# A change to a kernel

A Trainium2 kernel in Tile. Each change is traced through the code before it is run; then its result is given, and at the end why.

## The inputs

From the reference program:

~~~python
D_MODEL = 1024
BATCH = 1
SEQ = 1024
DEPTH = 2
CTX_LEN = 256
GRID_W = 64
N_MIXERS = 3
EPS = 1e-6
D_FF = 4 * D_MODEL
ATTN_HEADS = 8
ATTN_HD = D_MODEL // ATTN_HEADS // 2
ATTN_VD = 2 * ATTN_HD
QK_COLS = ATTN_HEADS * 2 * ATTN_HD
V_COLS = ATTN_HEADS * ATTN_VD
Q_BLOCK = 128
ROPE_BASE = 10000.0
S5_GROUP = 16
S5_GROUPS = D_MODEL // S5_GROUP
S5_STATE = 64
S5_CHUNK = 128
LRU_BW = 256
LRU_WIDTH = ((4 * D_MODEL // 3 + LRU_BW - 1) // LRU_BW) * LRU_BW
LRU_BLOCKS = LRU_WIDTH // LRU_BW
LRU_C = 8.0
CONV_W = 4
CONV_LEFT = 2
kernel_name = "hybrid_diffattn_s5_rglru_ctxprefix"
~~~

The reference program's inputs, by name, type and shape:

~~~text
x: float32 [1, 1024, 1024]
c: float32 [1, 1024]
ctx: float32 [1, 256, 1024]
c_ctx: float32 [1024]
ada_w: float32 [2, 1024, 6144]
ada_b: float32 [2, 6144]
norm_g: float32 [2, 4, 1024]
mlp_w1: float32 [2, 1024, 4096]
mlp_w2: float32 [2, 4096, 1024]
attn_w_qkv: float32 [1, 1024, 3072]
attn_w_o: float32 [1, 1024, 1024]
attn_lambda: float32 [1, 4, 64]
attn_subln: float32 [1, 128]
s5_a_re: float32 [1, 2, 64, 64]
s5_a_im: float32 [1, 2, 64, 64]
s5_b_re: float32 [1, 2, 64, 64, 16]
s5_b_im: float32 [1, 2, 64, 64, 16]
s5_c_re: float32 [1, 2, 64, 16, 64]
s5_c_im: float32 [1, 2, 64, 16, 64]
s5_log_dt: float32 [1, 2, 64]
s5_d: float32 [1, 1024]
s5_w_glu: float32 [1, 1024, 2048]
lru_w_in: float32 [0, 1024, 3072]
lru_conv_w: float32 [0, 4, 1536]
lru_conv_b: float32 [0, 1536]
lru_w_gate: float32 [0, 2, 2, 6, 256, 256]
lru_b_gate: float32 [0, 2, 2, 1536]
lru_a_param: float32 [0, 2, 1536]
lru_w_out: float32 [0, 1536, 1024]
~~~

## The kernel

This version passes the check below. Parts that the changes do not touch are left out, as marked.

~~~python
import numpy as np
import concourse.bass as bass
import concourse.tile as tile
from concourse import mybir
F32 = mybir.dt.float32
F32R = mybir.dt.float32r
I32 = mybir.dt.int32
AF = mybir.ActivationFunctionType
ALU = mybir.AluOpType
AX = mybir.AxisListType
KB = 256
EPS = 1e-6
# ... lines 13 to 52 left out
class Prog:
# ... lines 54 to 66 left out
    def fv(self, off, *dims):
        return self.view(self.F, off, dims)
    def rv(self, off, *dims):
        return self.view(self.R, off, dims)
    def hv(self, off, *dims):
        return self.view(self.H, off, dims)
    def wv(self, off, *dims):
        return self.view(self.W, off, dims)
# ... lines 75 to 87 left out
    def stages(self, fns, gap=None):
        at = max([self.epi_at] + [at + len(f) for at, f in self.epi]) if gap is None else self.epi_at
        self.epi.append((at, list(fns)))
        self.epi_at = at + (gap or 1)
    def advance(self, n=1000):
        while n and self.epi:
            i = min(range(len(self.epi)), key=lambda j: self.epi[j][0])
            at, fns = self.epi[i]
            self.note("epi")
            fns.pop(0)()
            self.epi[i] = (at + 1, fns)
            if not fns:
                self.epi.pop(i)
            n -= 1
    def mm3(self, out, ah, al, bh, bl, first, last):
# ... lines 103 to 105 left out
        mm(out, al, bh, start=False, stop=last)
# ... lines 107 to 123 left out
    def rms(self, src, junk, n=1024):
        nc = self.nc
        st = self.stat.next()
        nc.scalar.activation(junk, src, AF.Square, accum_out=st[:, 0:1])
# ... lines 128 to 130 left out
    def setup(self):
# ... lines 132 to 137 left out
        rows, rows2, rows3 = self.fv(0, 128), self.fv(0.5, 128)[0:96], self.fv(1, 128)[0:64]
# ... lines 139 to 147 left out
        self.dma(rows[0:8, :], I["c"].rearrange("o (k p) -> (o k) p", p=128))
        self.dma(rows[8:16, :], I["c_ctx"].rearrange("(k p) -> k p", p=128))
        b = self.misc.next()
        nc.tensor.transpose(b[:, 0:16], rows[0:16, :], self.ident[0:16, 0:16])
# ... lines 152 to 199 left out
    def ada_half(self, l, seg, half, acc):
        nc = self.nc
        self.note("ada")
        for kk in range(4):
            w = shaped(self.raw.next(), (2, 512))
            c0 = 1024 * seg + 512 * half
# ... lines 206 to 214 left out
        m = self.modc[:, l, seg, :, 4 * half : 4 * half + 4]
        nc.vector.tensor_tensor(m, acc[:, 0:128].rearrange("p (j r) -> p r j", j=4)[:, 0:2], m, ALU.add)
        if seg == 1:
            nc.vector.tensor_scalar(m, m, 1.0, None, ALU.add)
            nc.vector.tensor_tensor(m, m, bcast(self.ng[:, l, 0, 4 * half : 4 * half + 4], 1, 2), ALU.mult)
# ... lines 220 to 247 left out
    def hgroups(self):
        return [(self.hv(0, 8, 512), self.hv(16, 8, 512)),
                (self.hv(32, 8, 512), self.hv(48, 8, 512)),
                (self.hv(64, 8, 256), self.hv(72, 8, 256))]
    def to_feature(self, tiles, A, B, hi, lo, banks, tmps, k, eng=None):
# ... lines 253 to 255 left out
        for i, t in enumerate(tiles):
            nc.tensor.transpose(b[:, 128 * i : 128 * i + 128], t[:, 128 * k : 128 * k + 128], self.ident)
        t = tmps.next()[:, 0:n]
        nc.vector.tensor_scalar(t, b[:, 0:n], A[:, k : k + 1], B[:, k : k + 1], ALU.mult, ALU.add)
        self.split(hi[:, k, :], lo[:, k, :], t, eng or nc.gpsimd)
    PAIRS = ((0, 1), (2, 3), (4,))
    def v_norm(self, g):
        tiles = []
        self.note("xnorm")
        xs = [self.xs.next() for _ in self.PAIRS[g]]
        for pr, x in zip(self.PAIRS[g], xs):
            self.pair_dma((self.I["x"][0], self.I["ctx"][0]), pr, x)
        for x in xs:
            for sl in range(2):
                r = self.rms(x[:, sl], self.f0(4.5, 1024))
                self.nc.gpsimd.tensor_scalar(x[:, sl], x[:, sl], r, 1.0, ALU.mult, ALU.mult)
                tiles.append(x[:, sl])
        return tiles
    def phase_v(self):
        nc, I = self.nc, self.I
        self.xs = Ring([self.f0(8.5 + 8 * i, 2, 1024) for i in range(4)] + [self.fv(0, 2, 1024)])
        tmps = [Ring([v(o, 512), v(o + 2, 512)]) for v, o in ((self.fv, 0), (self.wv, 12), (self.wv, 12))]
        self.hT = self.hgroups()
        A, B = self.modc[:, 0, 1], self.modc[:, 0, 0]
# ... lines 280 to 296 left out
        def feature(g, k, eng=None):
            self.note("feat")
            m = 1 if g == 2 else 0
            self.to_feature(tiles[g], A[:, m], B[:, m], self.hT[g][0], self.hT[g][1], banks[g], tmps[g], k, eng)
# ... lines 301 to 313 left out
        for half in range(2):
            for seg in (1, 0):
                self.ada_half(0, seg, half, self.bank(5 if seg else 7))
            kk = range(2 * half, 2 * half + 2)
            weights(load(self.raw, 0, kk), kk, [nc.vector if half else nc.gpsimd] * 2)
        self.raw = Ring([self.wv(4 * i, 1024) for i in range(3)])
# ... lines 320 to 327 left out
        tiles.append(self.v_norm(1))
# ... lines 329 to 333 left out
        tiles.append(self.v_norm(2))
        raws = load(Ring([self.f0(32.5, 1024), self.f0(36.5, 1024)]), 1, (3, 2))
        tok = [(g, i) for g in range(3) for i in range(len(self.G_TILES[g]))]
        for nb in range(2):
            for n, (g, i) in enumerate(tok[4 * (1 - nb) :]):
# ... lines 339 to 361 left out
    def proj_weights(self, h, T):
# ... lines 363 to 366 left out
        def split(half):
            hi, lo = self.wr.next()
            self.split(hi, lo, raw[:, 4 * half : 4 * half + 4], self.nc.gpsimd)
# ... lines 370 to 439 left out
    def maxima(self, u, p, sm):
        ts = self.nc.vector.tensor_scalar
        if u == 0:
            for t in range(2):
                for c in range(2):
                    i = 512 * t + 256 * c
                    ts(p[c][:, 256 * t : 256 * t + 256], self.PS[:, i : i + 256], 1.0, None, ALU.mult, ALU.min,
                       accum_out=sm[:, 2 * t + c : 2 * t + c + 1])
        else:
            for c in range(2):
                ts(p[c], self.PS[:, 1280 * c : 1280 * c + 1280], 1.0, None, ALU.mult, ALU.min, accum_out=sm[:, c : c + 1])
    def exps(self, u, c, p, sm, s0, sn):
        nc = self.nc
        if u == 0:
            for t in range(2):
                x = p[c][:, 256 * t : 256 * t + 256]
                nc.scalar.activation(x, x, AF.Exp, bias=sm[:, 2 * t + c : 2 * t + c + 1], scale=-1.0,
                                     accum_out=(sn if c else s0)[:, t : t + 1])
        else:
            nc.scalar.activation(p[c], p[c], AF.Exp, bias=sm[:, c : c + 1], scale=-1.0,
                                 accum_out=sn[:, 0:1] if c else s0[:, u + 1 : u + 2])
# ... lines 461 to 498 left out
    def b_start(self):
        self.rq, self.rs, self.rc = self.fv(0, 512), self.fv(2, 512), self.fv(4, 512)
        self.cosT, self.sinT = self.wv(8, 1024), self.wv(12, 1024)
        self.raw = Ring([self.wv(0, 1024), self.wv(4, 1024)])
# ... lines 503 to 523 left out
    def phase_b(self):
# ... lines 525 to 530 left out
        self.raw = Ring([self.wv(0, 1024)])
# ... lines 532 to 553 left out
        def values(h, pair, n):
            V = loaded[h, "v"]
            last = 2 if pair == 0 else 10
            for kt in range(4 * n, min(4 * n + 4, last)):
                self.mm3(pb[:, 0:256], V[0][:, kt], V[1][:, kt], self.wT[0][:, kt], self.wT[1][:, kt],
                         kt == 0, kt == last - 1)
# ... lines 560 to 577 left out
        nob, nrb = self.wv(4, 256), self.wv(5, 256)
        nhi, nlo = self.wv(6, 256).bitcast(F32R), self.wv(7, 256).bitcast(F32R)
# ... lines 580 to 587 left out
        def norm_pair(h, pair):
            nc.vector.scalar_tensor_tensor(nob, nob, self.sg, nrb, ALU.mult, ALU.mult)
            self.split(nhi, nlo, nob, nc.gpsimd)
            for j, t in enumerate((nhi, nlo)):
                self.dma(self.on[h, j, :, 256 * pair : 256 * pair + 256], t.bitcast(F32))
        cols7 = ((2, 0), (0, 0), (0, 256), (1, 0), (1, 256))
        buf6 = [(nob, nrb), (self.wv(6, 256), self.wv(7, 256))]
# ... lines 595 to 623 left out
        wraw6 = [shaped(self.wv(x, 1024), (2, 512)) for x in (0, 8, 12)]
# ... lines 625 to 668 left out
        with self.manual():
            for n in range(72 + 5):
# ... lines 671 to 707 left out
                for f in todo7:
                    f.pop(0)()
                    if f:
                        run7.append(f)
# ... lines 712 to 754 left out
                if pv:
                    self.note("pairout")
                    pair_out(*pv)
                    sums.append((n + 1, lambda a=pv: pair_sums(*a)))
                    if pv[0] == 7 and pv[1] < 4:
                        tail.append((n + 1, pv[1]))
# ... lines 761 to 773 left out
                if front and u % 2 == 0:
                    todo.append((n + 2, h, pair))
# ... lines 776 to 790 left out
                if tail and tail[0][0] == n:
                    run7.append(list(norm7(tail.pop(0)[1])))
            run7.append(list(norm7(4)))
# ... lines 794 to 817 left out
    def s5_prep(self):
# ... lines 819 to 822 left out
        fv = self.f0
# ... lines 824 to 887 left out
        def to_cols(rows, T, c0, n):
            for i in range(0, n, 4):
                b = self.misc.next()
                m = min(4, n - i)
                for j in range(m):
                    nc.tensor.transpose(b[:, 128 * j : 128 * j + 128],
                                        rows[:, i + j].rearrange("p a b -> p (a b)"), self.ident)
# ... lines 895 to 920 left out
        half = lambda h: r1[:, :, h].rearrange("p c q -> p q c")
        tt(ta, br, crb, ALU.mult)
        tt(tb, bi, cib, ALU.mult)
        tt(half(0), ta, tb, ALU.subtract)
# ... lines 925 to 927 left out
        tt(half(1), ta, tb, ALU.add)
# ... lines 929 to 952 left out
        for j, p in enumerate((pr, pi)):
# ... lines 954 to 1012 left out
    def s5_toeplitz(self, o):
# ... lines 1014 to 1018 left out
        for q in range(4):
            k = self.fv(o + 0.25 + 2.25 * (q % 2), 2, 15, 16)
            f0 = self.fv(o + 4.75 + 0.25 * (q % 2), 2, 16)
            ys = slice(2 * q, 2 * q + 2)
            kk = k.rearrange("p y m c -> p y (m c)")
            self.dma(kk[:, :, 0:128], kv[1][:, ys])
            self.dma(kk[:, :, 128:240], kv[0][:, ys, 16:128])
            self.dma(f0, kv[0][:, ys, 0:16])
# ... lines 1027 to 1030 left out
            self.dma(self.ktd.rearrange("(y g) c n -> (g c) y n", g=8)[:, ys], kk)
# ... lines 1032 to 1037 left out
    def s5_phases(self, o):
        nc = self.nc
        g = nc.gpsimd.tensor_tensor
        B, P, P16 = (self.fv(x, *d).bitcast(I32) for x, d in ((o, (128, 16)), (o + 8, (128,)), (o + 8.5, (128,))))
# ... lines 1042 to 1052 left out
        fill(B, 16, P)
        g(P16, B[:, :, 8], B[:, :, 8], ALU.add)
        self.dma(self.ptd[:, 5 * KB : 13 * KB], B.rearrange("p a b -> p (a b)"))
        yield
        A = self.fv(o, 128, 10).bitcast(I32)
        fill(A, 10, P16)
        self.dma(self.ptd[:, 0 : 5 * KB], A.rearrange("p a b -> p (a b)"))
        yield
    def phase_c(self):
# ... lines 1062 to 1064 left out
        G = [self.fv(44, 1024), self.fv(48, 1024)]
        for m in range(2):
            self.row_bc(G[m], 0, 2, m)
        xs = Ring([self.wv(0, 1024), self.wv(4, 1024), self.fv(52, 1024)])
        self.raw = Ring([self.wv(8, 1024), self.wv(12, 1024)])
# ... lines 1070 to 1072 left out
        A, B = self.modc[:, 0, 4], self.modc[:, 0, 3]
# ... lines 1074 to 1076 left out
        def finish(g, i, y):
            m = 1 if g == 2 else 0
            x, r = xs.next(), [None, None]
            a, b = t[i][:, 0:512], t[i][:, 512:1024]
            def s0():
                self.tile_dma(x0, i, x)
                st = self.stat.next()
                nc.scalar.activation(b, y, AF.Square, accum_out=st[:, 1:2])
                nc.scalar.activation(b, a, AF.Square, accum_out=st[:, 0:1])
# ... lines 1086 to 1089 left out
            def s1():
                nc.vector.scalar_tensor_tensor(b, y, r[0], G[m][:, 512:1024], ALU.mult, ALU.mult)
                nc.vector.scalar_tensor_tensor(a, a, r[0], G[m][:, 0:512], ALU.mult, ALU.mult)
# ... lines 1093 to 1098 left out
            self.stages((s0, s1, s2, s3), 2)
        def feature(g, k):
            m = 1 if g == 2 else 0
            return lambda: self.to_feature([t[i] for i in self.G_TILES[g]], A[:, m], B[:, m], self.hT[g][0],
# ... lines 1103 to 1105 left out
        for nb in range(2):
# ... lines 1107 to 1115 left out
            for g in order:
# ... lines 1117 to 1128 left out
                if nb:
                    self.stages([feature(g, k) for k in range(8)])
        self.advance()
    def mlp(self, l, hT, hid, hid4, wr, yacc, tmps, plan, nbg, last, done):
# ... lines 1133 to 1147 left out
            self.split(h, lo, r, eng)
            return h, lo
        def up(hid, g, w, c):
            n = 128 * len(tiles[g])
            self.note(f"up{g}")
            b = mb.next()[:, 0:n]
            for k in range(8):
                self.mm3(b, w[0][:, k], w[1][:, k], hT[g][0][:, k], hT[g][1][:, k], k == 0, k == 7)
            def square():
                self.note("sq")
                t = tmps.next()[:, 0:n]
                nc.scalar.activation(t, b, AF.Relu)
                nc.vector.tensor_tensor(t, t, t, ALU.mult)
                self.split(hid[0][:, c : c + n], hid[1][:, c : c + n], t)
            return square
        def down(hid, i, c, w, first):
            y = yb.next()
            self.note(f"down{i}")
            tk = slice(c, c + 128)
            for nb in range(2):
                n = slice(512 * nb, 512 * nb + 512)
                for j, h in enumerate(hid):
                    self.mm3(y[:, n], h[0][:, tk], h[1][:, tk], w[j][0][:, n], w[j][1][:, n], j == 0, j == len(hid) - 1)
            if first:
                return lambda: nc.vector.tensor_copy(yacc[i], y)
            return lambda: nc.vector.tensor_tensor(yacc[i], y, yacc[i], ALU.add)
        for f, groups in plan:
            if f == 0 and groups == (1,):
                self.advance()
            wu = [load1(2 * f + j) for j in range(2)]
            wd = [load2(2 * f + j) for j in range(2)]
            for j in range(2):
                for g in groups:
                    up(hid[j], g, wu[j], 128 * tiles[g][0])()
                    self.advance(2)
                self.step(nbg)
            for g in groups:
                for i in tiles[g]:
                    down(hid, i, 128 * i, wd, f == 0)()
                    self.advance(2)
        if l == 0:
            self.drain()
            self.raw = Ring([self.fv(x, 1024) for x in (44, 48, 52)])
        for gs in last:
            wu = [load1(28 + j) for j in range(4)]
            for g in gs:
                for j in range(4):
                    up(hid4[g][j], g, wu[j], 0)()
                    self.advance(2)
            wd = [load2(28 + j) for j in range(4)]
            if l == 0 and 1 in gs:
                raws = [self.raw.next() for _ in range(3)]
                for k in range(3):
                    self.ada_load(raws[k], 1, 2, k)
            for g in sorted(gs):
                for i in tiles[g]:
                    down(hid4[g], i, 128 * (i - tiles[g][0]), wd, False)()
                    done(i)
                    self.advance(2)
        if l == 0:
            for k in range(8):
                self.note("ada")
                self.ada_product(raws[k % 3], k, self.bank(7))
                if k < 5:
                    self.ada_load(raws[k % 3], 1, 2, k + 3)
        self.advance()
    def mlp0(self):
        self.last = []
        hid = [(self.rv(10 * j, 1280), self.rv(5 + 10 * j, 1280)) for j in range(2)]
        wr = Ring([(self.rv(20 + 8 * i, 1024), self.rv(24 + 8 * i, 1024)) for i in range(4)])
        self.yacc = [self.fv(4 * i, 1024) for i in range(10)]
        tmps = Ring([self.fv(40, 512), self.fv(42, 512)])
        self.raw = Ring([self.wv(4 * (i ^ 2), 1024) for i in range(4)])
        acc = self.bank(3)
        self.bg += [self.ada(0, 5, acc), self.rows_out(0, acc)] + [self.ada(1, seg, acc) for seg in (0, 1, 3)] + [self.rows_out(1, acc), self.s5_matrices(44, acc),
                                                                  self.s5_toeplitz(44), self.s5_phases(44)]
        plan = [(0, (2, 0)), (1, (2, 0)), (0, (1,)), (1, (1,))] + [(f, (2, 0, 1)) for f in range(2, 14)]
        hid4 = [[(self.rv(4 * j, 512), self.rv(4 * j + 2, 512)) for j in range(4)]] * 2
        hid4.append([(v(x, 256), v(x + 1, 256)) for v, x in ((self.rv, 16), (self.rv, 18), (self.hv, 28), (self.hv, 30))])
        self.mlp(0, self.hT, hid, hid4, wr, self.yacc, tmps, plan, 6, ((0,), (2, 1)), self.mlp0_done)
# ... lines 1228 to 1241 stand in the diff
        return self.hv({7: 32, 8: 64, 9: 68}.get(i, 4 * i), 1024).bitcast(F32)
    def m0_pair(self, i, junk):
        nc = self.nc
        v, pool = nc.vector, nc.gpsimd
        G, A, B = self.m0rows
# ... lines 1247 to 1257 stand in the diff
            self.rsqrt_guess(r, var, tmp)
# ... lines 1259 to 1274 stand in the diff
        G, A, B = self.m0rows
        y, x, junk = self.yacc[i], self.m0x(i), self.PS[:, 1536:2048]
        st = self.tl.next()
        ms, half, var, r, tmp = (st[:, j : j + 1] for j in range(5))
        def squares(row):
            def run():
                for h in range(2):
                    nc.scalar.activation(junk, y[:, 512 * h : 512 * h + 512], AF.Square, accum_out=half if h else ms)
                pool.tensor_tensor(w, y, row, ALU.mult)
            return run
        def guess():
            v.tensor_tensor(ms, ms, half, ALU.add)
            v.tensor_scalar(var, ms, 1.0 / 1024, EPS, ALU.mult, ALU.add)
            self.rsqrt_guess(r, var, tmp)
        def residual():
            self.rsqrt_newton(r, var, tmp)
            v.scalar_tensor_tensor(y, w, r, x, ALU.mult, ALU.add)
        def modulate():
            self.rsqrt_newton(r, var, tmp)
            v.scalar_tensor_tensor(y, w, r, B, ALU.mult, ALU.add)
        return [squares(G), guess, residual, squares(A), guess, modulate]
    def rms2(self, src):
        nc = self.nc
        st = self.stat.next()
        for h in range(2):
            nc.scalar.activation(self.bank(3), src[:, 512 * h : 512 * h + 512], AF.Square, accum_out=st[:, h : h + 1])
        nc.vector.tensor_tensor(st[:, 0:1], st[:, 0:1], st[:, 1:2], ALU.add)
        nc.vector.tensor_scalar(st[:, 1:2], st[:, 0:1], 1.0 / 1024, EPS, ALU.mult, ALU.add)
        self.rsqrt(st[:, 2:3], st[:, 1:2], st[:, 3:4])
        return st[:, 2:3]
    def s5(self):
        nc = self.nc
        v, act, pool, mm = nc.vector, nc.scalar, nc.gpsimd, nc.tensor.matmul
        U = shaped(self.U[:, 0 : 64 * 192], (64, 192))
        ggs = [self.view(self.U, 48, (8, 8, 16)), self.fv(38, 8, 8, 16)]
        u = self.fv(36, 4, 8, 16)
        r8 = self.r8
        At, Bt = self.fv(42.5, 128, 10).bitcast(I32), self.fv(47.5, 128, 16).bitcast(I32)
        A0, B0 = self.hv(36, 2, 4, 10).bitcast(I32), self.hv(37, 2, 4, 16).bitcast(I32)
        phs = [(self.fv(x, 4, 160), self.fv(x + 2.5, 4, 160)) for x in (0, 24.5, 7.5)]
        ts = [[(self.fv(x, 4, 160), self.fv((29.5, 20)[d], 4, 160)) for x in ((5, 12.5), (15, 17.5))[d]] for d in range(2)]
        cs = [[(self.fv(x, 4, 128), self.fv(y, 4, 128)) for x, y in (((5, 32), (12.5, 34)), ((15, 22.5), (17.5, 22.5)))[d]]
              for d in range(2)]
        slots = []
        for b in (self.hv(64, 4096).bitcast(F32), self.wv(0, 4096)):
            slots.append((shaped(b[:, 0:1536], (2, 4, 192)), shaped(b[:, 1536:2560], (2, 4, 128)),
                          shaped(b[:, 2560:3072], (4, 128)), shaped(b[:, 3072:4096], (2, 4, 128)), b))
        gT = self.gT = self.hgroups()[0:2]
        raws4 = [self.view(self.U, 4 * k, (1024,)) for k in range(8)]
        raws5 = [self.fv(x, 1024) for x in (43, 47, 51, 8, 0)] + [self.view(self.U, 32 + 4 * k, (1024,)) for k in range(3)]
        def load_x(n):
            self.dma(slots[n % 2][4][:, 0:1536], self.recd[n, :, 0:1536])
        def load_w(n):
            b = slots[n % 2][4]
            self.dma(b[:, 1536:3072], self.recd[n, :, 1536:3072])
            for h in range(2):
                self.dma(b[64 * h : 64 * h + 64, 3072:4096], self.recd[n, 64 - 64 * h : 128 - 64 * h, 1536:2560])
        def transposed(pr, q):
            y = self.fv(8 * pr, 2, 1024).rearrange("p s (g c) -> p g s c", c=16)[:, 16 * q : 16 * q + 16]
            c0 = 0 if pr == 4 else 32 + 32 * pr
            v.transpose(U[:, 16 * q : 16 * q + 16, c0 : c0 + 32], y)
        def phase(n, d):
            x0, P = 64 * d + 4 * n, phs[(2 * n + d) % 3][0].bitcast(I32)
            a, b = (At[:, x0 : x0 + 4], Bt[:, x0 : x0 + 4]) if n else (A0[:, d], B0[:, d])
            pool.tensor_tensor(P.rearrange("p x (a b) -> p x a b", b=16), bcast(a, 3, 16), bcast(b, 2, 10), ALU.add)
        def trig(n, d):
            Ps, Pc = phs[(2 * n + d) % 3]
            act.activation(Pc, Ps.bitcast(I32), AF.Sin, scale=0.5 * UNPHASE)
            act.activation(Ps, Ps.bitcast(I32), AF.Sin, scale=UNPHASE)
            act.activation(Pc, Pc, AF.Square)
            act.activation(Pc, Pc, AF.Copy, scale=-2.0, bias=1.0)
        def xbank(n, d, j):
            b = 1024 * ((4 * n + 2 * d + j) % 3)
            return self.PS[:, b : b + 1024]
        def inputs(n, d):
            X = slots[n % 2][0]
            cols = slice(0, 160) if d == 0 else slice(32, 192)
            for j in range(2):
                b = xbank(n, d, j)
                for i in range(4):
                    o = 512 * (i // 2) + 160 * (i % 2)
                    mm(b[:, o : o + 160], X[:, d, i, 64 * j : 64 * j + 128], U[:, 4 * n + i, cols], start=True, stop=True)
        def rotate(n, d):
            (Ps, Pc), (t1, t2) = phs[(2 * n + d) % 3], ts[d][n % 2]
            for j, (t, P) in enumerate(((t1, Pc), (t2, Ps))):
                b = xbank(n, d, j)
                x = bass.AP(b.tensor, b.offset + (159 if d else 0),
                            [list(b.ap[0]), [512, 2], [160, 2], [-1 if d else 1, 160]])
                four = lambda a: a.rearrange("p (a b) n -> p a b n", b=2)
                v.tensor_tensor(four(t), x, four(P), ALU.mult)
        def scan(n, d):
            t1, t2 = ts[d][n % 2]
            x0 = 64 * d + 4 * n
            for i in range(4):
                v.tensor_tensor_scan(t2[:, i], r8[:, x0 + i : x0 + i + 1].to_broadcast([128, 160]), t1[:, i], 0.0,
                                     ALU.mult, ALU.add)
        def back(eng, n, d, j):
            Ps, Pc = phs[(2 * n + d) % 3]
            o = cs[d][n % 2][j]
            if d:
                o = bass.AP(o.tensor, o.offset + 127, [list(o.ap[0]), [128, 4], [-1, 128]])
            h = slice(31, 159)
            eng.tensor_tensor(o, ts[d][n % 2][1][:, :, h], (Ps if j else Pc)[:, :, h], ALU.mult)
        def outputs(n):
            X, W1, T, W2, _ = slots[n % 2]
            for i in range(4):
                o = self.bank(6 + n % 2)[:, 128 * i : 128 * i + 128]
                mm(o, U[:, 4 * n + i, 32:160], T[:, i], start=True, stop=False)
                for d in range(2):
                    for j, W in enumerate((W1, W2)):
                        mm(o, cs[d][n % 2][j][:, i], W[:, d, i], start=False, stop=d == 1 and j == 1)
        def tr(kb, g, b):
            for i in range(4):
                nc.tensor.transpose(b[:, 128 * i : 128 * i + 128], ggs[kb % 2][:, 4 * g + i].rearrange("p g c -> p (g c)"), self.ident)
        def tr_out(kb, g, b):
            hi, lo = gT[g][0][:, kb], gT[g][1][:, kb]
            act.activation(hi, b, AF.Copy, scale=0.5)
# ... lines 1392 to 1413 stand in the diff
            act.activation(U[:, 0:16, 160:192], U[:, 0:16, 0:32], AF.Copy)
            phase(0, 0)
            phase(0, 1)
            trig(0, 0)
            load_x(1)
            load_w(1)
            for n in range(19):
                run, m = n < 16, n - 2
                gelu = 0 <= m < 16
                bank, other = self.bank(6 + n % 2), self.bank(7 - n % 2)
                y = shaped(bank, (4, 8, 16))
                lo = tr_out((n - 4) // 2, n % 2, other) if n >= 4 else None
                if 1 <= n <= 16:
                    back(pool, n - 1, 1, 1)
                if gelu:
                    act.activation(u, y, AF.Square, scale=float(np.sqrt(0.044715)))
                if run:
                    trig(n, 1)
                    inputs(n, 0)
                if 0 < n < 15:
                    phase(n + 1, 0)
                if run:
                    rotate(n, 0)
                if lo:
                    lo()
                if gelu:
                    v.scalar_tensor_tensor(u, u, 1.0, y, ALU.add, ALU.mult)
                    act.activation(u, u, AF.Tanh, scale=float(np.sqrt(2.0 / np.pi)))
                if run:
                    inputs(n, 1)
                    t1, t2 = ts[0][n % 2]
                    pool.tensor_tensor(t1, t1, t2, ALU.add)
                if gelu:
                    pool.tensor_scalar(u, u, 1.0, 1.0, ALU.mult, ALU.add)
                if 0 < n < 15:
                    trig(n + 1, 0)
                if run:
                    scan(n, 0)
                    if n == 0:
                        fill((4, 1), (4, 2), (4, 3))
                        act.activation(U[:, 16:64, 160:192], U[:, 16:64, 0:32], AF.Copy)
                        phase(1, 0)
                        trig(1, 0)
                    rotate(n, 1)
                if gelu:
                    gv = ggs[m // 2 % 2].rearrange("p t g c -> p g t c")
                    v.tensor_tensor(gv[:, 4 * (m % 2) : 4 * (m % 2) + 4], u, y, ALU.mult)
                if run:
                    back(v, n, 0, 0)
                    back(pool, n, 0, 1)
                    t1, t2 = ts[1][n % 2]
                    v.tensor_tensor(t1, t1, t2, ALU.add)
                    scan(n, 1)
                    back(v, n, 1, 0)
                if n == 0:
                    v.tensor_copy(self.adat, self.bank(7)[:, 0:256])
                if n == 16:
                    self.ada_cols(1, 2, self.bank(5))
                    for k, w in enumerate(raws4):
                        self.ada_product(w, k, self.bank(3))
                if 1 <= n <= 16:
                    outputs(n - 1)
                if n + 1 < 16:
                    phase(n + 1, 1)
                if 3 <= n < 19:
                    tr((n - 3) // 2, 1 - n % 2, bank)
                if n == 13:
                    for k, w in enumerate(raws4):
                        self.ada_load(w, 1, 4, k)
                if n == 15:
                    for k, w in enumerate(raws5):
                        self.ada_load(w, 1, 5, k)
                if n == 17:
                    self.ada_end(1, 4, self.bank(3))
                    for k, w in enumerate(raws5):
                        self.ada_product(w, k, self.bank(5))
                if n + 2 < 16:
                    load_x(n + 2)
                if 1 <= n and n + 1 < 16:
                    load_w(n + 1)
            tr_out(7, 1, bank)()
            self.ada_end(1, 5, self.bank(5))
    def glu(self):
# ... lines 1497 to 1499 left out
        G = self.fv(32, 1024)
        for _ in self.rows_out(1, self.bank(3)):
            pass
        self.row_bc(G, 1, 2, 0)
# ... lines 1504 to 1506 left out
        self.raw = Ring([self.wv(4 * i, 1024) for i in range(4)])
        self.hT = self.gT
        spare = [self.hv(64 + 4 * i, 1024).bitcast(F32) for i in range(4)]
        halves = [shaped(self.hv(64 + 8 * i, 2048).bitcast(F32), (2, 1024))[:, :, 512:1024] for i in range(2)]
        self.act_set("natural_log_exp_and_others")
        for g in range(2):
# ... lines 1513 to 1533 left out
            if g == 0:
                self.glu_done(0, y1, G, spare, tmps, Ring([self.bank(6), self.bank(7)]))
        self.advance()
        self.glu_done(1, y1, G, [self.fv(36, 1024), self.wv(0, 1024)] + halves, tmps, Ring([self.bank(3)]))
    def glu_done(self, g, y1, G, xs, tmps, tb):
        nc = self.nc
        A, B = self.modc[:, 1, 4, 0], self.modc[:, 1, 3, 0]
        def finish(t, x):
# ... lines 1542 to 1547 left out
            def s1():
                nc.vector.scalar_tensor_tensor(y, y, r[0], G, ALU.mult, ALU.mult)
# ... lines 1550 to 1555 left out
            self.stages((s0, s1, s2, s3), 1)
        tiles = range(4 * g, 4 * g + 4)
        for t, x in zip(tiles, xs):
            finish(t, x)
        self.stages([lambda k=k: self.to_feature([y1[t] for t in tiles], A, B, self.hT[g][0], self.hT[g][1], tb, tmps, k)
                     for k in range(8)])
    def mlp1(self):
        self.raw = Ring([self.wv(4 * i, 1024) for i in range(1, 4)])
        hid = [(self.hv(64 + 8 * j, 1024), self.hv(68 + 8 * j, 1024)) for j in range(2)]
# ... lines 1565 to 1567 left out
        self.xs = Ring([self.fv(32, 1024), self.fv(36, 1024)])
        plan = [(0, (0,)), (1, (0,)), (0, (1,)), (1, (1,))] + [(f, (0, 1)) for f in range(2, 14)]
        hid4 = [[(self.hv(64 + 4 * j, 512), self.hv(66 + 4 * j, 512)) for j in range(4)]] * 2
        self.mlp(1, self.hT, hid, hid4, wr, self.yacc, tmps, plan, 0, ((0,), (1,)), self.mlp1_done)
    def mlp1_done(self, t):
        nc = self.nc
        G, y = self.wv(0, 1024), self.yacc[t]
        if t == 0:
            self.row_bc(G, 1, 5, 0)
        x = self.xs.next()
        self.dma(x, self.xc[t])
        r = self.rms2(y)
        nc.vector.scalar_tensor_tensor(y, y, r, G, ALU.mult, ALU.mult)
        nc.gpsimd.tensor_tensor(y, x, y, ALU.add)
        self.dma(self.out[0].rearrange("(c t) d -> t c d", t=8)[t], y)
    def run(self):
        tc = self.tc
        pool = lambda name, **kw: tc.tile_pool(name=name, bufs=1, **kw)
        with pool("cst") as self.cst, pool("psp", space=bass.MemoryType.PSUM) as psp, \
# ... lines 1587 to 1603 left out
            self.raw = Ring([self.wv(4 * i, 1024) for i in range(4)])
            self.misc = Ring([self.bank(i) for i in range(6, 8)])
            with pool("r0") as rp, pool("fc") as cp:
                self.R, self.F = rp.tile([128, 59 * KB], F32R, name="R0"), cp.tile([128, 8 * KB], F32, name="FC")
                with pool("f0") as fp:
# ... lines 1609 to 1613 left out
                    self.raw = Ring([self.wv(4 * i, 1024) for i in range(4)] + [self.f0(24.5 + 4 * i, 1024) for i in range(4)])
                    self.mark("V")
                    self.phase_v()
                self.mark("B")
# ... lines 1618 to 1623 left out
                if self.stop == "B":
                    return
            with pool("f2") as fp:
                self.F = fp.tile([128, 56 * KB], F32, name="F2")
                with pool("r2") as rp:
                    self.R = rp.tile([128, 52 * KB], F32R, name="R2")
                    self.raw = Ring([self.wv(4 * i, 1024) for i in range(4)])
# ... lines 1631 to 1654 left out
            with pool("r4") as rp, pool("f4") as fp:
# ... lines 1656 to 1659 left out
                if self.stop == "G":
# ... lines 1661 to 1678 left out
def kernel(**inputs):
# ... lines 1680 to 1688 left out
    with tile.TileContext(nc, **TILE_KW) as tc:
        Prog(tc, aps, out).run()
    r = _run(nc, [arrays], core_ids=[0])
    return r.results[0]["out_x"]
~~~

## The check

Each version is built for the chip and then run in the instruction-level simulator with its race detector on. The run must end, and the outputs must be finite and agree with the reference within bounds. A version can fail by a data race, a semaphore race, a deadlock, NaN or inf, wrong values, a read of memory that it has not written, or a refusal by the build. The simulator fills memory that was never written with NaN and refuses most reads of bytes that still belong to an earlier tile. Tile gives a tile its slot at its first write; tiles of one tag take their slots in the order in which the code first writes them, while other ready work may be reordered; a deadlock over slots is found when the kernel is built.

## Change 1, to the kernel above

~~~diff
--- before.py
+++ after.py
@@ -1228,14 +1228,16 @@
     def mlp0_done(self, i):
         if i in (0, 8):
             m = i // 8
-            rows = ((self.wv(12, 1024), self.hv(72, 1024).bitcast(F32), self.hv(76, 1024).bitcast(F32)) if m else
-                    (self.wv(0, 1024), self.wv(4, 1024), self.wv(8, 1024)))
+            rows = ([self.hv(x, 1024).bitcast(F32) for x in (40, 72, 76)] if m else
+                    [self.wv(x, 1024) for x in (0, 4, 8)])
             for t, (l, seg) in zip(rows, ((0, 5), (1, 1), (1, 0))):
                 self.row_bc(t, l, seg, m)
             self.m0rows = rows
         self.tile_dma(self.xa, i, self.m0x(i))
         if i > 7:
-            self.last.append(self.m0_last(i, self.fv(40, 1024) if i == 9 else self.wv(0, 1024)))
+            fns = self.m0_last(i, self.fv(40, 1024) if i == 9 else self.wv(12, 1024))
+            self.stages(fns[0:3], 1)
+            self.last.append(fns[3:])
         elif i % 2:
             self.stages(self.m0_pair(i - 1, self.PS[:, 1536:2048]), 2)
     def m0x(self, i):
@@ -1247,11 +1249,14 @@
         ys, xs = [self.yacc[i], self.yacc[i + 1]], [self.m0x(i), self.m0x(i + 1)]
         st = self.tl.next()
         ms, half, var, r, tmp = (st[:, 2 * j : 2 * j + 2] for j in range(5))
-        def squares():
-            for j, y in enumerate(ys):
-                for h in range(2):
-                    nc.scalar.activation(junk, y[:, 512 * h : 512 * h + 512], AF.Square,
-                                         accum_out=(half if h else ms)[:, j : j + 1])
+        def squares(row):
+            def run():
+                for j, y in enumerate(ys):
+                    for h in range(2):
+                        nc.scalar.activation(junk, y[:, 512 * h : 512 * h + 512], AF.Square,
+                                             accum_out=(half if h else ms)[:, j : j + 1])
+                    pool.tensor_tensor(y, y, row, ALU.mult)
+            return run
         def guess():
             v.tensor_tensor(ms, ms, half, ALU.add)
             v.tensor_scalar(var, ms, 1.0 / 1024, EPS, ALU.mult, ALU.add)
@@ -1259,16 +1264,13 @@
         def residual():
             self.rsqrt_newton(r, var, tmp)
             for j, y in enumerate(ys):
-                v.scalar_tensor_tensor(y, y, r[:, j : j + 1], G, ALU.mult, ALU.mult)
-                pool.tensor_tensor(y, xs[j], y, ALU.add)
-            for j, y in enumerate(ys):
+                v.scalar_tensor_tensor(y, y, r[:, j : j + 1], xs[j], ALU.mult, ALU.add)
                 self.tile_dma(self.xb, i + j, y, store=True)
         def modulate():
             self.rsqrt_newton(r, var, tmp)
             for j, y in enumerate(ys):
-                v.scalar_tensor_tensor(y, y, r[:, j : j + 1], A, ALU.mult, ALU.mult)
-                (v if j else pool).tensor_tensor(y, y, B, ALU.add)
-        return [squares, guess, residual, squares, guess, modulate]
+                v.scalar_tensor_tensor(y, y, r[:, j : j + 1], B, ALU.mult, ALU.add)
+        return [squares(G), guess, residual, squares(A), guess, modulate]
     def m0_last(self, i, w):
         nc = self.nc
         v, pool = nc.vector, nc.gpsimd
@@ -1392,22 +1394,19 @@
             return lambda: v.scalar_tensor_tensor(lo, b, 0.5, hi.bitcast(F32), ALU.mult, ALU.subtract)
         for t, c0, w in ((A0, 0, 10), (B0, 5 * KB, 16)):
             self.dma(t, self.ptd[:, c0 : c0 + 128 * w].rearrange("p (d x w) -> p d x w", d=2, w=w)[:, :, 0:4])
-        load_x(0)
-        load_w(0)
         def fill(*todo):
             for a in todo:
                 transposed(*a)
-        s6, s7 = self.last
-        for f in s6[0:3] + s7[0:1] + s6[3:4] + s7[1:2]:
-            f()
+        s8, s9 = self.last
+        load_x(0)
         fill(*((0, q) for q in range(4)))
         fill((1, 0), (2, 0), (3, 0))
-        for f in s7[2:3] + s6[4:6] + s7[3:4]:
+        for f in s8 + s9[0:1]:
             f()
         fill(*((pr, q) for pr in (3, 1, 2) for q in range(1, 4)))
         with self.manual():
-            s7[4]()
-            s7[5]()
+            for f in s9[1:]:
+                f()
             transposed(4, 0)
             self.dma(self.fv(42.5, 13 * KB).bitcast(I32), self.ptd)
             self.act_set("silu_and_others")
~~~

### Trace

1. The hunks in order.
- `mlp0_done`, rows: for m=1 the G row moves from `self.wv(12, 1024)` to `hv(40)`. A and B stay at `hv(72)` and `hv(76)`. For m=0 they stay at wv 0, 4, 8.
- `mlp0_done`, tail: the scratch `w` of tile 8 moves from wv(0) to wv(12). The first three functions of tiles 8 and 9 become epilogue stages, and `fns[3:]` goes to `self.last`.
- `m0_pair` squares: a Pool multiply `y = y * row` follows the two ACT squares of each tile.
- `m0_pair` residual and modulate: each becomes one `scalar_tensor_tensor`, with `xs[j]` or `B` as the last tensor. The return list passes G and A.
- `s5`: `load_x(0)` moves below `s8, s9 = self.last`. The call `load_w(0)` is removed. The remaining functions of tiles 8 and 9 are called in a new order, and `s9[1:]` runs under `self.manual()`.

2. Row G at hv(40). `hgroups` puts group 1 hi at hv 32..48, so hv 40..44 belongs to hT[1]. Are those bytes still wanted when `row_bc` writes them? The last plan is `((0,), (2, 1))`. For gs=(2,1), all `up` calls of groups 2 and 1 are issued before `for g in sorted(gs)`, and tile 8 comes after tiles 4..7. `m0x` puts tile 7 at hv 32..36. hid4 for group 2 uses rv 16, rv 18, hv 28 and hv 30, each 256 wide. None of these meets hv 40..44. In `s5`, A0 is at hv(36) and B0 at hv(37), with 80 and 128 words per partition, so both end below hv 38. gT[1] hi with kb=4 first covers hv 40, long after tile 8 used G. The row is safe.

3. Scratch wv(12) for tile 8. With its stages now running beside those of pair 6, does it hit live rows? Pair 6 captured the m=0 rows at wv 0, 4 and 8, ending at wv 12. `self.raw` was replaced by fv 44, 48 and 52 before the last groups, so ada loads do not use wv 12..16. Tile 9 uses fv 40..44, whose `tmps` users are the `square` functions of earlier `up` calls. Neither meets a live buffer.

4. Stage order. Let `epi_at` be E when pair 6 is added with gap 2. It starts at E and leaves E+2. Tile 8 starts at E+2 and leaves E+3, and tile 9 starts at E+3. Each list pops from the front, so guess follows squares and residual follows guess. mlp ends with `self.advance()`, whose n=1000 empties the list. So `self.last` holds [squares(A), guess, modulate] for two tiles, with both residuals already called. The statistics cell comes from one `self.tl.next()` per tile, called at the same points as before. The ring's size is left out.

5. Arithmetic of `m0_pair`. ACT reads y for both squares first, then Pool writes y·G. The Square sum is therefore that of the unscaled y, as intended. The residual gives yG·r + x, the old result up to rounding order. `tile_dma(..., store=True)` reads y, then squares(A) rewrites y on Pool. That is a write after read on a tile whose dependencies Tile tracks. Modulate gives yA·r + B. All operands are SBUF fp32; junk is PSUM bank 3, written only by ACT here, and Pool touches no PSUM, as the Trainium skill's page "PSUM — Partial Sum Buffer" requires. This part closes.

6. `load_x(0)` at its new place. Slot 0 is `self.hv(64, 4096)`, hv 64..80. `load_x(0)` writes words 0..1536, which is hv 64..70, over m0x(8) at 64..68 and half of m0x(9) at 68..72. By step 4 both residuals, the only readers of x, are already issued. The remaining functions read y, w, A and B at other places. This load is now correctly placed.

7. `load_w(0)`. It would write words 1536..3072 (hv 70..76) and 3072..4096 (hv 76..80), over rows A and B, which `squares(A)` and `modulate` of tiles 8 and 9 still need. It therefore has to come after them. Where is it now? The calls of `load_w` left in `s5` are these.
- Before the loop: `load_w(1)`, into slot 1.
- Inside it: `if 1 <= n and n + 1 < 16: load_w(n + 1)`. At n=0 there is none, n=1 gives `load_w(2)`, n=8 gives `load_w(9)`, and n=14 gives `load_w(15)`.

The hunk's new side runs from `return lambda` to `self.act_set("silu_and_others")` in 19 lines, matching its header, and none of them is `load_w(0)`. The loader is a local function of `s5`, so no line outside can call it. `load_x(0)` covers only words 0..1536. Index 0 has no weight load.

8. Who reads those bytes? At n=1, `outputs(n - 1)` is `outputs(0)`, on `slots[0]`. It takes T = words 2560..3072 (hv 74..76), W1 = 1536..2560 (hv 70..74) and W2 = 3072..4096 (hv 76..80). The next write to them is `load_w(2)`, issued later in the same trip n=1. So `outputs(0)` multiplies by whatever was there before.

9. What was there? hv 70..72 is the second half of m0x(9), loaded by `tile_dma`. hv 72..76 is row A from `row_bc(t, 1, 1, 1)`, and hv 76..80 is row B. All of it was written and is finite. Could H be a fresh tile in `s5`, making this NaN or a stale-tile read? Its allocation is left out. H spans 80 KiB, W 16, F2 56, and R2 or U 52: 204 KiB. A second H of 80 KiB beside the first cannot fit in the 208 KiB the SBUF page allows trn2, and the closures in `self.last` still need rows in the old one. So it is the same H, and the read is of written bytes in the same tile. No unwritten-memory rule trips.

10. The old order issued `load_x(0)` and `load_w(0)` before the residual and modulate of tiles 8 and 9, on the same addresses. By the printed lines that disturbed tiles 8 and 9, which are context tokens (tiles 0..7 hold the 1024 sequence tokens). They reach the output only through the S5 prefix. That is a different extent from the present fault and does not supply the missing weights.

11. Extent of the fault. `outputs(0)` makes groups 0..3, 64 of 1024 channels, for all 1024 tokens. T should be the local Toeplitz part. It becomes a modulation row that is the same on all 128 partitions, so its matmul adds 128 input values times entries of row A. W1 and W2 likewise hold tile 9's x and rows A and B. The result enters tanh and multiply, then gT, then the GLU that mixes it into every output channel. The values are finite and unrelated to the reference.

12. The manual block. `s9[1:]` is guess and modulate of tile 9, then `transposed(4, 0)` reads yacc[8] and yacc[9] after both modulates. `load_x(1)` and `load_w(1)` write wv 0..16, including w of tile 8 at wv(12), after its last use. Nothing fails here.

13. Weighing. The residual placement, row G and the scratch move all close. The removed `load_w(0)` is certain on every schedule: no remaining line writes slot 0's weights before `outputs(0)`. No hang follows, since no wait depends on that DMA and Tile orders the read against earlier writers. The forecast is finite output that disagrees with the reference.

Verdict before the run: it gives wrong values (chance of passing: 4 in 100).

### Result

The version produced NaN or inf.

~~~text
NonfiniteError: dt.float32@PS_66_set+256:[[4096, 128], [1, 256]]_acted has 5352 nonfinite elements, 16.3330078125%
~~~

## Trying a fix

Steps 7 and 8 found it: `load_w(0)` is gone, so `outputs(0)` uses leftovers. The 5352 nonfinite elements, 16.33 % of 128 by 256 values at `PS` offset 256, are likely an exponential in the left-out GLU lines overflowing on the oversized result. The load must follow `s9[1:]`.

~~~diff
--- before.py
+++ after.py
@@ -1408,4 +1408,5 @@
             for f in s9[1:]:
                 f()
+            load_w(0)
             transposed(4, 0)
             self.dma(self.fv(42.5, 13 * KB).bitcast(I32), self.ptd)
~~~

After `s9[1:]` the last readers of `hv(72)` and `hv(76)` are issued, and the residual of tile 9 has finished with `hv(70)` to `hv(72)`. The load fills words 1536 to 4096 before `outputs(0)`, and no space is added. Its wait is on the same modulate that the following `self.ptd` load already needs for `fv(42.5)`. The remaining risk is a hidden fault in left-out lines, such as the size of `self.tl` or the queue choice in the manual block. Chance of passing: 90 in 100.

The patched version passed the check.

The run confirms that the missing weight load was the fault; the patched version was not run on a chip. It does not confirm the route to nonfinite values: the try guessed, as "likely", at an exponential in left-out lines. The patch cures the fault. It gives up only the early issue of `load_w(0)`, which rows A and B at `hv(72)` and `hv(76)` rule out; they stood there before the change too. No hunk was tested alone.

## Why change 1 failed

The deciding rule comes from the code: each slot's operands must be loaded before their first reader. Before the change, `load_w(0)` stood ahead of the calls on `self.last`, and so ahead of `outputs(0)`. Tile orders the accesses that the code issues, but it cannot supply a load that was never issued. A chip would also compute with the wrong weights; whether it would reach inf was not run.

The trace in hindsight. Steps 7 and 8 found the missing load, and step 9 is right that the stale operands are written and finite. The error is in steps 11 and 13: "The values are finite and unrelated to the reference" and "The forecast is finite output" infer finite results from finite operands, and no magnitude was followed. Tanh bounds only the factor `u`, to between 0 and 2 after the added 1, so for large positive `y` the product, halved in `tr_out`, is still about as large as `y`. `glu` then selects `natural_log_exp_and_others`, a set that holds Exp. That a gate built from Exp overflowed there is likely, but it rests on left-out lines.

Step 10 says that the old order "disturbed tiles 8 and 9". The printed addresses support that overlap, but the old kernel passes, and no run shows its effect or why the bounds tolerate it. The patched version lacks the overlap: `load_x(0)` follows both residuals, and `load_w(0)` follows the last reads of rows A and B.

To carry over. When a prologue load is moved to spare a shared buffer, check that every slot index still has its load before its first reader. If stale finite data would stand in, follow its magnitude through any later exponential before forecasting finite wrong values.
